# A change to a kernel

A Trainium2 kernel in raw Bass. Each change is traced through the code before it is run; then its result is given, and at the end why.

## The inputs

From the reference program:

~~~python
D_MODEL = 1024
BATCH = 1
SEQ = 2048
DEPTH = 1
D_LRU = D_MODEL // 2
D_CM = D_MODEL - D_LRU
D_MIX = D_LRU + D_CM
LRU_HEADS = 8
LRU_HEAD_DIM = D_LRU // LRU_HEADS
CM_GROUPS = 8
CONV_SHORT = 4
CONV_LONG = 31
LRU_C = 8.0
D_FF = ((8 * D_MODEL + 3 * 256 - 1) // (3 * 256)) * 256
D_IN = 2 * D_LRU + 2 * D_CM
EPS = 1e-6
kernel_name = "hymba_style_rglru_conformer_hybrid"
_drawn_inputs = setup_inputs
def setup_inputs(seed: int = 0) -> dict:
    key = jax.random.key(seed)
    ks = jax.random.split(key, 24)
    f32 = jnp.float32
    def nrm(k, shape, fan_in, scale=1.0):
        return jax.random.normal(k, shape, f32) * (scale * fan_in ** -0.5)
    def gain(k, shape):
        return 1.0 + 0.05 * jax.random.normal(k, shape, f32)
    def bias(k, shape):
        return 0.02 * jax.random.normal(k, shape, f32)
    u = jax.random.uniform(ks[9], (DEPTH, D_LRU), f32, 0.9, 0.999)
    a0 = u ** (1.0 / LRU_C)
    lru_lambda = jnp.log(a0) - jnp.log1p(-a0)
    return {
        "x": jax.random.normal(ks[0], (BATCH, SEQ, D_MODEL), f32),
        "norm_mix": gain(ks[1], (DEPTH, D_MODEL)),
        "w_in": nrm(ks[2], (DEPTH, D_MODEL, D_IN), D_MODEL),
        "conv4_w": nrm(ks[3], (DEPTH, CONV_SHORT, D_LRU), CONV_SHORT),
        "conv4_b": bias(ks[4], (DEPTH, D_LRU)),
        "gate_a_w": nrm(ks[5], (DEPTH, LRU_HEADS, LRU_HEAD_DIM, LRU_HEAD_DIM), LRU_HEAD_DIM),
        "gate_a_b": bias(ks[6], (DEPTH, D_LRU)),
        "gate_x_w": nrm(ks[7], (DEPTH, LRU_HEADS, LRU_HEAD_DIM, LRU_HEAD_DIM), LRU_HEAD_DIM),
        "gate_x_b": bias(ks[8], (DEPTH, D_LRU)),
        "lru_lambda": lru_lambda,
        "dw31_w": nrm(ks[10], (DEPTH, CONV_LONG, D_CM), CONV_LONG),
        "dw31_b": bias(ks[11], (DEPTH, D_CM)),
        "cm_ln_g": gain(ks[12], (DEPTH, D_CM)),
        "cm_ln_b": bias(ks[13], (DEPTH, D_CM)),
        "out_norm_lru": gain(ks[14], (DEPTH, D_LRU)),
        "out_norm_cm": gain(ks[15], (DEPTH, D_CM)),
        "w_out": nrm(ks[16], (DEPTH, D_MIX, D_MODEL), D_MIX, 0.5),
        "norm_ffn": gain(ks[17], (DEPTH, D_MODEL)),
        "w_gate": nrm(ks[18], (DEPTH, D_MODEL, D_FF), D_MODEL),
        "w_up": nrm(ks[19], (DEPTH, D_MODEL, D_FF), D_MODEL),
        "w_down": nrm(ks[20], (DEPTH, D_FF, D_MODEL), D_FF, 0.5),
        "norm_final": gain(ks[21], (D_MODEL,)),
    }
def setup_inputs(seed=0):
    import zlib
    import numpy as np
    out = dict(_drawn_inputs(seed))
    spreads = {}
    factors = {'gate_a_b': 8.0,
     'gate_x_b': 8.0,
     'dw31_b': 4.316,
     'cm_ln_g': 2.988,
     'cm_ln_b': 8.0,
     'out_norm_lru': 4.092,
     'out_norm_cm': 3.473,
     'norm_ffn': 3.088}
    for name, (base, spread) in spreads.items():
        noise = np.random.default_rng([zlib.crc32(name.encode()), seed]).standard_normal(out[name].shape)
        drawn = base * np.exp(spread * noise) if base else spread * noise
        out[name] = __import__('jax').numpy.asarray(drawn.astype(out[name].dtype))
    for name, factor in factors.items():
        out[name] = (out[name] * factor).astype(out[name].dtype)
    return out
~~~

## The kernel

This version passes the check below. Parts that the changes do not touch are left out, as marked.

~~~python
from contextlib import ExitStack
import concourse.bass as bass
from concourse import mybir
ALU = mybir.AluOpType
ACT = mybir.ActivationFunctionType
F32 = mybir.dt.float32
F32R = mybir.dt.float32r
BF16 = mybir.dt.bfloat16
P = 128
TILE = 512
KIB = 1024
EPS = 1e-6
LRU_C = 8.0
SCRATCH = 1024
def hybrid_block(nc, x, norm_mix, w_in, conv4_w, conv4_b, gate_a_w, gate_a_b, gate_x_w, gate_x_b,
                 lru_lambda, dw31_w, dw31_b, cm_ln_g, cm_ln_b, out_norm_lru, out_norm_cm,
                 w_out, norm_ffn, w_gate, w_up, w_down, norm_final, out):
    S, D = x.shape[1], x.shape[2]
    CH = conv4_b.shape[1]
    NJ = CH // P
    KD = D // P
    F = w_gate.shape[2]
    TAPS4, TAPS31 = conv4_w.shape[1], dw31_w.shape[1]
    HALF = 2 * TILE
    NH = S // HALF
    NS = HALF // TILE
    NT = S // P
    TPH = HALF // P
    UNITS = NH * NJ
# ... lines 30 to 33 left out
    PAD4, PAD31 = TAPS4 - 1, TAPS31 - 1
# ... lines 35 to 42 left out
    R_DW, R_DWB = 0, TAPS31
# ... lines 44 to 52 left out
    with ExitStack() as ctx:
# ... lines 54 to 56 left out
        def sem(name):
            return ctx.enter_context(nc.semaphore(name))
        h_hi = at("h_hi", [P, KD, HALF], F32R, 0)
        h_lo = at("h_lo", [P, KD, HALF], F32R, 32 * KIB)
# ... lines 61 to 68 left out
        w_hi = [at(f"w_hi{s}", [P, 2, KD, P], F32R, (64 + 16 * s) * KIB) for s in range(2)]
        w_lo = [at(f"w_lo{s}", [P, 2, KD, P], F32R, (72 + 16 * s) * KIB) for s in range(2)]
        gel = [at(f"gel{s}", [P, HALF], F32, (96 + 4 * s) * KIB) for s in range(2)]
# ... lines 72 to 79 left out
        t_hi = [at(f"t_hi{s}", [P, KD, P], F32R, (128 + 8 * s) * KIB) for s in range(2)]
        t_lo = [at(f"t_lo{s}", [P, KD, P], F32R, (132 + 8 * s) * KIB) for s in range(2)]
        uw = at("uw", [P, HALF], F32, 144 * KIB)
        su = at("su", [P, HALF], F32, 148 * KIB)
        ib = at("ib", [P, HALF], F32, 152 * KIB)
        sg = at("sg", [P, HALF], F32, 156 * KIB)
        dst = [at(f"dst{s}", [P, HALF], F32, (160 + 4 * s) * KIB) for s in range(2)]
        y_raw = [at(f"y_raw{n}", [P, KD, P], F32, o * KIB) for n, o in enumerate((90, 112, 144, 148))]
        y_hi = [at(f"y_hi{n}", [P, KD, P], F32R, o * KIB) for n, o in enumerate((104, 120, 152, 160))]
        y_lo = [at(f"y_lo{n}", [P, KD, P], F32R, o * KIB) for n, o in enumerate((96, 124, 156, 164))]
        wd_raw = at("wd_raw", [P, 2, D], F32, 144 * KIB)
        act_gate = [at(f"act_gate{n}", [P, TILE], F32, (152 + 2 * n) * KIB) for n in range(4)]
        xt = [at(f"xt{s}", [P, D], F32, (168 + 4 * s) * KIB) for s in range(3)]
        gw_raw = at("gw_raw", [P, NJ, 2, P], F32, 180 * KIB)
        xl = at("xl", [P, HALF + 32], F32, 184 * KIB)
        glu = [at(f"glu{s}", [P, HALF + 32], F32, 184 * KIB + 4224 * (1 + s)) for s in range(2)]
        x2 = at("x2", [P, TPH, D], F32, 168 * KIB)
        nd = [at(f"nd{m}", [P, NJ, TILE], F32, o * KIB) for m, o in enumerate((168, 64, 144, 64))]
        nrs = [at(f"nrs{m}", [P, TILE], F32, o * KIB) for m, o in enumerate((176, 88, 94, 88))]
        ny = [at(f"ny{m}", [P, NJ, TILE], F32, o * KIB) for m, o in enumerate((200, 72, 152, 72))]
        nsq = [at(f"nsq{m}", [P, NJ, TILE], F32, o * KIB) for m, o in enumerate((208, 80, 160, 80))]
# ... lines 101 to 119 left out
        xh = small("xh", NJ * PAD4)
        gh = small("gh", NJ * PAD31)
        hl = small("hl", NJ)
        eps = small("eps", 1)
        assert base + o <= nc.sbuf_usable_end, (base, o)
# ... lines 125 to 131 stand in the diff
        ps = [b[:, :] for b in ps]
        f32 = lambda ap: ap.bitcast(F32)
        s_par = sem("par_loaded")
        s_gw = sem("gate_weights_loaded")
        s_gmix = sem("g_row_loaded")
# ... lines 137 to 141 left out
        s_dve = sem("dve_step")
# ... lines 143 to 154 left out
        s_pair = [sem(f"pair_done{b}") for b in range(4)]
        s_free = [sem(f"pair_free{b}") for b in range(4)]
        s_tap0 = sem("tap0_done")
        s_conv4 = sem("conv4_done")
        s_chi = sem("c_hi_ready")
# ... lines 160 to 166 stand in the diff
        s_root = sem("root_ready")
        s_a = sem("a_ready")
        s_ir = sem("i_ready")
        s_ic = sem("ic_done")
        s_sic = sem("sqrt_times_ic")
# ... lines 172 to 174 left out
        s_dst = [sem(f"d_stored{s}") for s in range(2)]
        s_yst = [sem(f"y_stored{s}") for s in range(2)]
        s_nld = [sem(f"norm_loaded{m}") for m in range(S // TILE)]
        s_fold = sem("chunks_summed")
        s_mean = sem("mean_done")
        s_dc = sem("centred")
# ... lines 181 to 192 left out
        s_yswst = [sem(f"swish_stored{m}") for m in range(S // TILE)]
# ... lines 194 to 211 left out
        s_h2ld = [sem(f"h2_reloaded{st}") for st in range(NS)]
        s_x2ld = sem("x2_reloaded")
        s_fstd = sem("final_std")
        s_o = sem("out_row_ready")
# ... lines 216 to 224 stand in the diff
        CONV4_AT_LAST, SCAN_AT_LAST = 9, 11
        NORM_STEP = {2: 2, 3: 5}
        TURN_FIRST = {(1, 0, 0): 0, (1, 0, 4): 1, (1, 1, 0): 2, (1, 1, 4): 3}
        TURN_REST = {(0, 0, 1): 4, (0, 0, 5): 5, (0, 1, 1): 6, (0, 1, 5): 7}
# ... lines 229 to 231 left out
        def aux_x(g):
            return g if g < TPH else g + NS * (NJ - 1)
        def aux_g(u, st):
            return (TPH if u < NJ - 1 else NT) + NS * u + st
# ... lines 236 to 241 left out
        AUX_USES = NT + NS * UNITS
        def turned(w):
            if w < TPH:
                return t_hi[w % 2], t_lo[w % 2], slice(0, P)
            return h2_hi, h2_lo, slice((w - TPH) * P, (w - TPH + 1) * P)
        def w_out_gain(k):
            return col(k % NJ, R_ONL if k < NJ else R_ONC)
        block = ctx.enter_context(nc.Block())
        @block.sync
        def _(sp_):
# ... lines 252 to 260 left out
                load_pair_from(q, w_in_r[:, :, c0:c0 + P], w_in_r[:, :, c0 + CH:c0 + CH + P])
            def load_x(g):
                if g >= 3:
                    sp_.wait_ge(s_aux_done[1], aux_x(g - 3) + 1)
# ... lines 265 to 271 stand in the diff
                sp_.wait_ge(s_fin, u + 1)
                sp_.dma_start(y_scr[j, :, h * HALF:(h + 1) * HALF], gel[u % 2][:, :]).then_inc(s_yst[u % 2], 16)
            load_x(0)
            sp_.dma_start(g_row[:, :], norm_mix.broadcast_to([P, D])).then_inc(s_gmix, 16)
# ... lines 276 to 278 left out
            rows = [(dw31_w[0], R_DW, TAPS31), (dw31_b, R_DWB, 1), (conv4_w[0], R_C4, TAPS4), (conv4_b, R_C4B, 1),
# ... lines 280 to 284 left out
            for g, w in enumerate((gate_a_w, gate_x_w)):
# ... lines 286 to 292 left out
            def load_norm(m):
                cols = slice(m * TILE, (m + 1) * TILE)
                sp_.dma_start(nd[m][:, :, :], d_scr[:, :, cols].rearrange("j p s -> p j s")).then_inc(s_nld[m], 16)
                sp_.dma_start(ny[m][:, :, :], y_scr[:, :, cols].rearrange("j p s -> p j s")).then_inc(s_nld[m], 16)
            def store_swish(m):
                cols = slice(m * TILE, (m + 1) * TILE)
                sp_.wait_ge(s_ysw, NJ * (m + 1))
                sp_.dma_start(d_scr[:, :, cols].rearrange("j p s -> p j s"), nd[m][:, :, :]).then_inc(s_yswst[m], 16)
            def units_stored(n):
                for s in range(2):
                    sp_.wait_ge(s_dst[s], 16 * n // 2)
# ... lines 304 to 310 left out
            def load_raw(q):
                if q < PPAIRS:
                    load_pair(q)
                elif q < PPAIRS + WOQ:
                    load_w_out(q - PPAIRS)
            def load_y(w):
                if w >= 2:
                    sp_.wait_ge(s_ylo, w - 1)
                cols = slice(w * P, (w + 1) * P)
                sp_.dma_start(y_raw[yb(w)][:, 0:NJ], y_scr[:, :, cols].rearrange("j p s -> p j s")).then_inc(s_yl[w % 2], 16)
                sp_.dma_start(y_raw[yb(w)][:, NJ:KD], d_scr[:, :, cols].rearrange("j p s -> p j s")).then_inc(s_yl[w % 2], 16)
# ... lines 322 to 328 left out
            def store_h2(w):
                cols = slice(w * P, (w + 1) * P)
# ... lines 331 to 333 left out
                sp_.dma_start(hhi_scr[:, :, cols], f32(t_hi[w % 2][:, :, :])).then_inc(s_h2st[w % 2], 16)
                sp_.dma_start(hlo_scr[:, :, cols], f32(t_lo[w % 2][:, :, :])).then_inc(s_h2st[w % 2], 16)
            load_raw(2)
            load_raw(3)
            for u in range(UNITS):
# ... lines 339 to 343 left out
                elif u == UNITS - 1:
                    sp_.wait_ge(s_pair[3], PPAIRS)
# ... lines 346 to 408 left out
            for h in range(NH):
# ... lines 410 to 421 left out
                if h + 1 < NH:
                    for st in range(NS):
                        cols = slice(st * TILE, (st + 1) * TILE)
                        sp_.wait_ge(s_pair[2 * st + 1], PPAIRS + 2 * FI * (h + 1))
                        sp_.dma_start(f32(h2_hi[:, :, cols]), hhi_scr[:, :, cols]).then_inc(s_h2ld[st], 16)
                        sp_.dma_start(f32(h2_lo[:, :, cols]), hlo_scr[:, :, cols]).then_inc(s_h2ld[st], 16)
# ... lines 428 to 436 left out
        def _(pool):
# ... lines 438 to 442 left out
            g.memset(xl[:, 0:PAD4], 0.0).then_inc(s_init, 1)
            g.memset(glu[0][:, 0:PAD31], 0.0).then_inc(s_init, 1)
            g.memset(glu[1][:, 0:PAD31], 0.0).then_inc(s_init, 1)
# ... lines 446 to 452 left out
            def output(u):
                pool.wait_ge(s_h, u + 1)
                g.tensor_tensor(gel[u % 2][:, :], gel[u % 2][:, :], cv[u % 2][:, :], ALU.mult).then_inc(s_fin, 1)
            split_lo(0)
            split_lo(1)
            def gated(u):
                h, j = divmod(u, NJ)
                s = u % 2
                for st in range(NS):
                    t = glu[s][:, PAD31 + st * TILE:PAD31 + (st + 1) * TILE]
                    pool.wait_ge(s_free[2 * st], 2 * u + 1)
                    pool.wait_ge(s_free[2 * st + 1], 2 * u + 1)
                    g.tensor_tensor(t, t, sg[:, st * TILE:(st + 1) * TILE], ALU.mult).then_inc(s_glu, 1)
                halo = gh[:, j * PAD31:(j + 1) * PAD31]
                if h == 0:
                    pool.wait_ge(s_glu, (NS + 1) * u + NS)
                    g.tensor_copy(halo, glu[s][:, HALF:HALF + PAD31]).then_inc(s_glu, 1)
                else:
                    pool.wait_ge(s_conv31, u - 1)
                    g.tensor_copy(glu[s][:, 0:PAD31], halo).then_inc(s_glu, 1)
            def gated_input(u):
                pool.wait_ge(s_ir, NS * (u + 1))
                pool.wait_ge(s_clo, u + 1)
                g.tensor_tensor(cv[u % 2][:, :], cv[u % 2][:, :], ib[:, :], ALU.mult).then_inc(s_ic, 1)
            def decay(u):
                pool.wait_ge(s_te, 2 * (u + 1))
                g.tensor_scalar(uw[:, :], uw[:, :], 1.0, None, ALU.add).then_inc(s_p, 1)
                pool.wait_ge(s_p, 2 * u + 1)
                g.tensor_tensor(uw[:, :], uw[:, :], su[:, :], ALU.mult).then_inc(s_p, 1)
                pool.wait_ge(s_p, 2 * u + 2)
                g.tensor_scalar(su[:, :], uw[:, :], -2.0, None, ALU.add).then_inc(s_q, 1)
                pool.wait_ge(s_q, 2 * u + 1)
                g.tensor_tensor(su[:, :], su[:, :], uw[:, :], ALU.mult).then_inc(s_q, 1)
            def scan_input(u):
                pool.wait_ge(s_root, u + 1)
                pool.wait_ge(s_ic, u + 1)
                g.tensor_tensor(su[:, :], su[:, :], cv[u % 2][:, :], ALU.mult).then_inc(s_sic, 1)
            def fold(m, what):
                into = ny[m] if what == "lru" else nsq[m]
# ... lines 492 to 494 left out
                g.tensor_tensor(into[:, 0:2], source[:, 0:2], source[:, 2:4], ALU.add).then_inc(s_fold, 1)
                pool.wait_ge(s_fold, folded(m, what) - 1)
                g.tensor_tensor(into[:, 0], into[:, 0], into[:, 1], ALU.add).then_inc(s_fold, 1)
# ... lines 498 to 523 left out
            pool.wait_ge(s_yst[0], 16 * UNITS // 2)
# ... lines 525 to 558 left out
        def _(act):
            a = nc.scalar
            steps = [0]
            def step(ins):
                steps[0] += 1
                ins.then_inc(s_act, 1)
                act.wait_ge(s_act, steps[0])
            def split_hi(q):
                act.wait_ge(s_w[q % 2], 32 * (q // 2 + 1))
                if q >= 2:
                    act.wait_ge(s_pair[3], q - 1)
                a.copy(w_hi[q % 2][:, :, :, :], w_raw[q % 2][:, :, :, :]).then_inc(s_whi, 1)
# ... lines 571 to 574 left out
            def x_hi(g):
                i = g % TPH
                for b in range(2):
                    act.wait_ge(s_aux_done[b], aux_x(g) + 1)
                    if g == TPH and b == 0:
                        act.wait_ge(s_pair[1], PPAIRS // NH)
                    if g == TPH + TPH // 2 and b == 0:
# ... lines 582 to 592 stand in the diff
            def squares_cm(m):
                act.wait_ge(s_dc, m + 1)
                a.activation(nsq[m][:, :, :], nd[m][:, :, :], ACT.Square).then_inc(s_sq, 1)
            def norm_std(m, bank):
                act.wait_ge(s_var, m + 1)
                a.activation(nrs[m][:, :], ps[bank], ACT.Sqrt, bias=eps[:, 0:1]).then_inc(s_nstd, 1)
            def norm_rms_lru(m, bank):
                act.wait_ge(s_rm2, m + 1)
                a.activation(rms[:, 8 * m:8 * m + 8:2], ps[bank][:, 0:4], ACT.Sqrt, bias=eps[:, 0:1]).then_inc(s_rsty, 1)
            def norm_rms_cm(m, bank):
                act.wait_ge(s_rm1, m + 1)
                a.activation(rms[:, 8 * m + 1:8 * m + 8:2], ps[bank][:, 0:4], ACT.Sqrt, bias=eps[:, 0:1]).then_inc(s_rsts, 1)
            def norm_swish(m):
                act.wait_ge(s_dn, m + 1)
                for j in range(NJ):
                    a.activation(nd[m][:, j], nd[m][:, j], ACT.Silu, scale=col(j, R_LNG), bias=col(j, R_LNB)
# ... lines 609 to 611 left out
            def evacuate(u, st, first):
                s = u % 2
                cols = slice(st * TILE, (st + 1) * TILE)
                done = 2 * u + (1 if first else 2)
                act.wait_ge(s_pair[2 * st], done)
                if first:
# ... lines 618 to 639 stand in the diff
                act.wait_ge(s_free[2], 2 * u + 2)
                if h == 0:
                    step(a.copy(halo, xl[:, HALF:HALF + PAD4]))
                else:
                    step(a.copy(xl[:, 0:PAD4], halo))
# ... lines 645 to 647 left out
                a.activation(cv[u % 2][:, :], xl[:, 0:HALF], ACT.Identity, scale=col(j, R_C4), bias=col(j, R_C4B)
                             ).then_inc(s_tap0, 1)
            def gates(u):
                j = u % NJ
                for st in range(NS):
                    cols = slice(st * TILE, (st + 1) * TILE)
                    act.wait_ge(s_aux_done[0], aux_g(u, st) + 1)
                    if st == 0 and u >= 1:
                        act.wait_ge(s_h, u)
                    a.activation(uw[:, cols], ps[6], ACT.Sigmoid, bias=col(j, R_BA)).then_inc(s_rr, 1)
                    act.wait_ge(s_aux_done[1], aux_g(u, st) + 1)
                    if st == 0 and u >= 1:
                        act.wait_ge(s_ic, u)
                    a.activation(ib[:, cols], ps[7], ACT.Sigmoid, bias=col(j, R_BX)).then_inc(s_ir, 1)
            def gate_functions(u):
                j = u % NJ
                act.wait_ge(s_rr, NS * (u + 1))
                if u == 0:
                    act.wait_ge(s_rate, 3)
                a.activation(su[:, :], uw[:, :], ACT.Tanh, scale=rate[:, j:j + 1]).then_inc(s_te, 1)
                a.activation(uw[:, :], uw[:, :], ACT.Exp, scale=rate2[:, j:j + 1]).then_inc(s_te, 1)
# ... lines 669 to 672 left out
            def c_split(u):
                act.wait_ge(s_conv4, u + 1)
                if u >= 1:
                    act.wait_ge(s_aux_done[1], aux_g(u - 1, NS - 1) + 1)
                a.copy(c_hi[:, :], cv[u % 2][:, :]).then_inc(s_chi, 1)
# ... lines 678 to 690 left out
            act.wait_ge(s_gw, 16 * 4)
            a.copy(gw_hi[:, :, :, :], gw_raw[:, :, :, :]).then_inc(s_gws, 1)
            for u in range(UNITS):
                evacuate(u, 0, True)
# ... lines 695 to 706 stand in the diff
                    for g in range(TPH, TPH + 3):
                        x_std(g)
                if u == N0 + 2:
                    norm_swish(0)
# ... lines 711 to 742 left out
            def w_out_hi(n):
                q = PPAIRS + n
                act.wait_ge(s_w[q % 2], 32 * (q // 2 + 1))
                if n == 0:
                    act.wait_ge(s_pair[3], PPAIRS)
                for e in range(2):
                    ins = a.activation(wo_hi[:, 2 * n + e], w_raw[q % 2][:, e].rearrange("p k c -> p (k c)"),
                                       ACT.Copy, scale=w_out_gain(2 * n + e))
                ins.then_inc(s_whi, 1)
            def y_split(w):
# ... lines 753 to 755 left out
                a.copy(y_hi[yb(w)][:, :, :], y_raw[yb(w)][:, :, :]).then_inc(s_yhi, 1)
            w_out_hi(0)
            w_out_hi(1)
            gates(UNITS - 1)
            act.wait_ge(s_fin, UNITS - 1)
            y_split(0)
            gate_functions(UNITS - 1)
            w_out_hi(2)
            w_out_hi(3)
            squares_lru(1)
            y_split(1)
            squares_cm(1)
            root(UNITS - 1)
# ... lines 769 to 775 stand in the diff
                if used is not None:
                    act.wait_ge(s_pair[3], used)
                a.copy(wf_hi[b][:, :, :, :], w_raw[b][:, :, :, :]).then_inc(s_whi, 1)
            def down_hi(loaded, used):
# ... lines 780 to 782 left out
                a.copy(wd_hi[:, :, :], wd_raw[:, :, :]).then_inc(s_wdhi, 1)
            def h2_hi(w):
                hi, _, cols = turned(w)
                if w == 0:
                    act.wait_ge(s_wlo, PPAIRS + WOQ)
                elif 2 <= w < TPH:
                    act.wait_ge(s_h2st[w % 2], 32 * (w // 2))
                elif w == TPH:
                    act.wait_ge(s_yswst[3], 16)
                for b in range(2):
                    act.wait_ge(s_tr[b], w + 1)
                    a.copy(hi[:, 4 * b:4 * b + 4, cols],
                           ps[6 + b].rearrange("p (k s) -> p k s", k=4)).then_inc(s_h2hi, 1)
# ... lines 796 to 826 left out
            def gate_and_hidden(h, i, more):
                for b in range(2):
                    pairs = PPAIRS + 2 * FI * h + b + 1
                    for st in range(NS):
                        n = 2 * b + st
                        act.wait_ge(s_pair[2 * st], pairs + 2 * i)
                        a.activation(act_gate[n][:, :], ps[2 * st], ACT.Silu).then_inc(s_free[2 * st], 1)
                        act.wait_ge(s_free[2 * st + 1], pairs + 2 * i)
                        if n % 2 == 0:
                            act.wait_ge(s_out[3], NT + 4 * FI * h + 4 * i)
                        a.copy(f_hi[b][:, st * TILE:(st + 1) * TILE], act_gate[n][:, :]).then_inc(s_fhi, 1)
# ... lines 838 to 856 left out
        def _(dve):
            v = nc.vector
            steps = [0]
            def step(ins):
                steps[0] += 1
                ins.then_inc(s_dve, 1)
                dve.wait_ge(s_dve, steps[0])
            def x_norm(g):
# ... lines 865 to 868 left out
                v.scalar_tensor_tensor(out=xt[g % 3][:, :], in0=xt[g % 3][:, :], scalar=rstd[:, g:g + 1],
                                       in1=g_row[:, :], op0=ALU.mult, op1=ALU.mult).then_inc(s_xn, 1)
            def x_lo(g):
                i = g % TPH
                for b in range(2):
                    dve.wait_ge(s_hhi, 2 * g + b + 1)
                    cols = slice(i * P, (i + 1) * P)
                    v.tensor_tensor(h_lo[:, 4 * b:4 * b + 4, cols], ps[6 + b].rearrange("p (k s) -> p k s", k=4),
                                    f32(h_hi[:, 4 * b:4 * b + 4, cols]), ALU.subtract).then_inc(s_hlo, 1)
            def parameters():
                dve.wait_ge(s_part, 1)
                v.tensor_copy(par[:, :], ps[3][:, 0:NJ * NR]).then_inc(s_parc, 1)
# ... lines 881 to 884 left out
            def decay_rate():
# ... lines 886 to 901 left out
                v.tensor_scalar(rate[:, :], poly[:, :], LRU_C / 2, None, ALU.mult).then_inc(s_rate, 1)
                v.tensor_scalar(rate2[:, :], poly[:, :], -LRU_C, None, ALU.mult).then_inc(s_rate, 1)
# ... lines 904 to 918 left out
            def norm_centre(m, bank):
                dve.wait_ge(s_mean, m + 1)
                v.tensor_tensor(nd[m][:, :, :], nd[m][:, :, :], ps[bank][:, None, :].broadcast_to([P, NJ, TILE]),
                                ALU.subtract).then_inc(s_dc, 1)
            def norm_scale(m):
# ... lines 924 to 926 left out
                v.tensor_tensor(nd[m][:, :, :], nd[m][:, :, :], nrs[m][:, None, :].broadcast_to([P, NJ, TILE]),
                                ALU.mult).then_inc(s_dn, 1)
            def norm_rms(m):
                dve.wait_ge(s_rsty, m + 1)
                dve.wait_ge(s_rsts, m + 1)
                v.reciprocal(rms[:, 8 * m:8 * m + 8], rms[:, 8 * m:8 * m + 8]).then_inc(s_rms, 1)
            def conv4(u):
                s, j = u % 2, u % NJ
                dve.wait_ge(s_tap0, u + 1)
                for k in range(1, TAPS4):
                    ins = v.scalar_tensor_tensor(out=cv[s][:, :], in0=xl[:, k:k + HALF], scalar=col(j, R_C4 + k),
                                                 in1=cv[s][:, :], op0=ALU.mult, op1=ALU.add)
                    if k == TAPS4 - 1:
                        ins.then_inc(s_conv4, 1)
                    else:
                        step(ins)
            def scan(u):
# ... lines 944 to 949 left out
                v.tensor_tensor_scan(cv[s][:, :], uw[:, :], su[:, :], 0.0 if h == 0 else hl[:, j:j + 1],
                                     ALU.mult, ALU.add).then_inc(s_h, 1)
                if h == 0:
                    dve.wait_ge(s_h, u + 1)
                    v.tensor_copy(hl[:, j:j + 1], cv[s][:, HALF - 1:HALF]).then_inc(s_hl, 1)
            def w_out_lo(n):
                q = PPAIRS + n
                dve.wait_ge(s_whi, q + 1)
                for e in range(2):
                    k = 2 * n + e
                    ins = v.scalar_tensor_tensor(out=wo_lo[:, k], in0=w_raw[q % 2][:, e].rearrange("p k c -> p (k c)"),
                                                 scalar=w_out_gain(k), in1=f32(wo_hi[:, k]),
                                                 op0=ALU.mult, op1=ALU.subtract)
                ins.then_inc(s_wlo, 1)
            def add_row(w):
                if w == 4:
                    norm_rms(1)
                if w % 4 == 0:
                    dve.wait_ge(s_rms, w // 4 + 1)
                dve.wait_ge(s_xr[w % 4], 16 * (w // 4 + 1))
                row = x2[:, w % TPH]
                for group in range(2):
                    for dh in range(2):
                        e = 2 * group + dh
                        cols = slice(dh * TILE, (dh + 1) * TILE)
                        dve.wait_ge(s_out[e], w + 1)
                        if group:
                            dve.wait_ge(s_outf[dh], w + 1)
                        v.scalar_tensor_tensor(out=row[:, cols], in0=ps[e],
                                               scalar=rms[:, 2 * w + group:2 * w + group + 1],
                                               in1=row[:, cols], op0=ALU.mult, op1=ALU.add).then_inc(s_outf[e], 1)
# ... lines 981 to 989 stand in the diff
                                x_norm(TPH + g)
                            if place == X_LO_AT[g]:
                                x_lo(TPH + g)
                    if place == {NJ - 1: CONV4_AT_X, UNITS - 1: CONV4_AT_LAST}.get(u, CONV4_AT):
                        conv4(u)
                    if place == CENTRE_AT and u == N0:
# ... lines 996 to 1004 stand in the diff
                        w_out_lo(W_OUT_AT.index(place))
# ... lines 1006 to 1026 stand in the diff
                conv31(u)
            scan(UNITS - 1)
            def h2_lo(w):
                i = w % TPH
                hi, lo, cols = turned(w)
                for b in range(2):
                    dve.wait_ge(s_h2hi, 2 * w + b + 1)
                    v.tensor_tensor(lo[:, 4 * b:4 * b + 4, cols], ps[6 + b].rearrange("p (k s) -> p k s", k=4),
                                    f32(hi[:, 4 * b:4 * b + 4, cols]), ALU.subtract).then_inc(s_h2lo, 1)
            for w in range(NT):
                i, g = w % TPH, w
                if w:
                    add_row(w)
# ... lines 1040 to 1050 left out
                v.scalar_tensor_tensor(out=hn[w % 2][:, :], in0=x2[:, i], scalar=rstd[:, w:w + 1], in1=g_row[:, :],
                                       op0=ALU.mult, op1=ALU.mult).then_inc(s_hn, 1)
                for m, first in NORM_STEP.items():
# ... lines 1054 to 1057 left out
                    if w - first == 4:
                        norm_rms(m)
            h2_lo(NT - 1)
            def hidden(h, i):
                for b in range(2):
                    pairs = PPAIRS + 2 * FI * h + b + 1
                    for st in range(NS):
                        n = 2 * b + st
                        done = 4 * FI * h + n + 1
                        dve.wait_ge(s_free[2 * st], pairs + 2 * i)
                        dve.wait_ge(s_pair[2 * st + 1], pairs + 2 * i)
                        v.tensor_tensor(act_gate[n][:, :], act_gate[n][:, :], ps[2 * st + 1], ALU.mult
                                        ).then_inc(s_free[2 * st + 1], 1)
                        dve.wait_ge(s_fhi, done + 4 * i)
                        v.tensor_tensor(f_lo[b][:, st * TILE:(st + 1) * TILE], act_gate[n][:, :],
                                        f32(f_hi[b][:, st * TILE:(st + 1) * TILE]), ALU.subtract
                                        ).then_inc(s_flo, 1)
            def down_sum(h, i, e):
# ... lines 1076 to 1083 left out
                v.tensor_tensor(x2[:, t, dh * TILE:(dh + 1) * TILE], x2[:, t, dh * TILE:(dh + 1) * TILE],
                                ps[4 + bank], ALU.add).then_inc(s_outf[bank], 1)
            def final_row(h, t):
# ... lines 1087 to 1093 left out
                v.scalar_tensor_tensor(out=hn[n % 2][:, :], in0=x2[:, t], scalar=rstd[:, t:t + 1], in1=gfin[:, :],
                                       op0=ALU.mult, op1=ALU.mult).then_inc(s_o, 1)
# ... lines 1096 to 1106 left out
        def _(pe):
            def product(bank, lhs, rhs, chunks, start=True, stop=True, before=None):
                for n, c in enumerate(chunks):
                    if before:
                        before(c)
                    first, last = start and n == 0, stop and n == len(chunks) - 1
                    pe.matmul(bank, lhs[0](c), rhs[0](c), start=first, stop=False)
# ... lines 1114 to 1119 stand in the diff
                    if tile_ready:
                        tile_ready(st)
                    for e in range(2):
                        if used is not None:
                            pe.wait_ge(s_free[2 * st + e], used)
                        product(ps[2 * st + e],
                                (lambda k: whi[:, e, k], lambda k: wlo[:, e, k]),
                                (lambda k: hhi[:, k, cols], lambda k: hlo[:, k, cols]),
                                range(KD), before=turn and (lambda k: turn(st, e, k))).then_inc(s_pair[2 * st + e], 1)
            def turn_x(g):
                pe.wait_ge(s_xn, g + 1)
                for b in range(2):
                    free_aux(b, aux_x(g))
                    for k in range(4):
                        c = (4 * b + k) * P
                        mm = pe.transpose(ps[6 + b][:, k * P:(k + 1) * P], xt[g % 3][:, c:c + P], ident[:, :])
                    mm.then_inc(s_aux_done[b], 1)
            def free_aux(b, use):
                turned = sum(aux_x(g) < use for g in range(NT))
                gates = sum(aux_g(u, st) < use for u in range(UNITS) for st in range(NS))
                if turned:
                    pe.wait_ge(s_hlo, 2 * (turned - 1) + b + 1)
                if gates:
                    pe.wait_ge(s_rr if b == 0 else s_ir, gates)
# ... lines 1144 to 1151 left out
            def norm_rows(m, what, bank, done):
                tile, chunks = summed(m, what)
                for j in range(chunks):
                    mm = pe.matmul(ps[bank], mean_w[:, :], tile[:, j], start=j == 0, stop=j == chunks - 1)
                mm.then_inc(done, 1)
            def norm_columns(m, what, bank, done):
                tile, chunks = summed(m, what)
                for t in range(TILE // P):
                    for j in range(chunks):
                        mm = pe.matmul(ps[bank][:, t:t + 1], tile[:, j, t * P:(t + 1) * P], mean_w[:, 0:1],
# ... lines 1162 to 1174 left out
            for j in range(NJ):
                mm = pe.transpose(ps[3][:, j * NR:(j + 1) * NR], par_rows[0:NR, j * P:(j + 1) * P], ident[0:NR, 0:NR])
# ... lines 1177 to 1179 left out
            def project(q):
                h, r = divmod(q, 2 * NJ)
                pe.wait_ge(s_wlo, q + 1)
                def tiles(st):
                    pe.wait_ge(s_hlo, 2 * (h * TPH + (st + 1) * TILE // P))
                    if q == 0 and st == 1:
                        pe.wait_ge(s_parc, 1)
                def turn(st, e, k):
                    if q % 2 == 1 and q > 1 and (st, e, k) == GATES_REST:
                        gates_tile(q // 2 - 1, 1)
                    if q in (2 * N0 + 2, 2 * N0 + 4) and (st, e, k) == NORM_BETWEEN:
                        pe.wait_ge(s_rr, NS * (q // 2 - 1))
                        pe.wait_ge(s_ir, NS * (q // 2 - 1))
                        if q == 2 * N0 + 2:
                            norm_mean(0, 6)
                        else:
                            norm_var(0, 7)
                            norm_sums_lru(0, 6)
                    if r == 0 and (st, e, k) in TURN_REST:
# ... lines 1199 to 1205 stand in the diff
                    pe.wait_ge(s_gws, 2)
                if u == N0:
                    pe.wait_ge(s_dc, 1)
                if u == N0 + 1:
                    pe.wait_ge(s_rsty, 1)
# ... lines 1211 to 1213 left out
            def gates_tile(u, st):
                j = u % NJ
                cols = slice(st * TILE, (st + 1) * TILE)
                for e in range(2):
                    free_aux(e, aux_g(u, st))
                    product(ps[6 + e], (lambda c: gw_hi[:, j, e], lambda c: gw_lo[:, j, e]),
                            (lambda c: c_hi[:, cols], lambda c: c_lo[:, cols]), range(1)
                            ).then_inc(s_aux_done[e], 1)
            for u in range(UNITS):
# ... lines 1223 to 1227 left out
            pe.wait_ge(s_rr, NS * (UNITS - 1))
            norm_sums_cm(0, 6)
            gates_ready(UNITS - 1)
            for st in range(NS):
                gates_tile(UNITS - 1, st)
            def turn_h2(w):
                pe.wait_ge(s_hn, w + 1)
                for b in range(2):
# ... lines 1236 to 1239 left out
                    for k in range(4):
                        c = (4 * b + k) * P
                        mm = pe.transpose(ps[6 + b][:, k * P:(k + 1) * P], hn[w % 2][:, c:c + P], ident[:, :])
                    mm.then_inc(s_tr[b], 1)
            free_aux(0, AUX_USES)
            norm_mean(1, 6)
            for b in range(4):
# ... lines 1247 to 1257 stand in the diff
                        norm_var(m, 5)
                    if w - first == 3:
                        pe.wait_ge(s_nstd, m + 1)
                        norm_sums_lru(m, 5)
# ... lines 1262 to 1264 left out
            for w in range(NT):
                b = yb(w)
                pe.wait_ge(s_ylo, w + 1)
                for group in range(2):
                    if group:
# ... lines 1270 to 1275 stand in the diff
                        if w:
                            pe.wait_ge(s_outf[e], w)
                        product(ps[e],
                                (lambda k: y_hi[b][:, k], lambda k: y_lo[b][:, k]),
                                (lambda k: wo_hi[:, k, cols], lambda k: wo_lo[:, k, cols]),
                                range(group * NJ, (group + 1) * NJ)).then_inc(s_out[e], 1)
                if w == 0:
                    free_aux(1, AUX_USES)
                    norm_sums_lru(1, 7)
                    pe.wait_ge(s_dc, 2)
# ... lines 1286 to 1292 left out
            def last_tiles(st):
                pe.wait_ge(s_h2lo, 2 * (TPH + (st + 1) * TILE // P))
                for e in range(2):
                    pe.wait_ge(s_outf[2 * st + e], NT)
            def iteration(h, i, first=False):
                for b in range(2):
                    pe.wait_ge(s_wlo, Q0 + 2 * FI * h + b + 1 + 2 * i)
                    if first and b == 0:
                        pair(wf_hi[b], wf_lo[b], h2_hi, h2_lo, PPAIRS, last_tiles, last_rows)
                    else:
                        pair(wf_hi[b], wf_lo[b], h2_hi, h2_lo, PPAIRS + 2 * FI * h + b + 2 * i)
                pe.wait_ge(s_wdlo, FI * h + 1 + i)
                for t0 in range(0, TPH, 2):
                    for c in range(2):
# ... lines 1307 to 1310 left out
                        for e in range(4):
                            t, dh = t0 + e // 2, e % 2
                            rows, cols = slice(t * P, (t + 1) * P), slice(dh * TILE, (dh + 1) * TILE)
                            if c == 0:
                                pe.wait_ge(s_outf[e], NT + 4 * FI * h + t0 // 2 + 4 * i)
                            mm = product(ps[4 + e], (lambda n: f_hi[n][:, rows], lambda n: f_lo[n][:, rows]),
                                         (lambda n: wd_hi[:, n, cols], lambda n: wd_lo[:, n, cols]),
# ... lines 1318 to 1347 left out
~~~

## The check

Each version is built for the chip and then run in the instruction-level simulator with its race detector on. The run must end, and the outputs must be finite and agree with the reference within bounds. A version can fail by a data race, a semaphore race, a deadlock, NaN or inf, wrong values, a read of memory that it has not written, or a refusal by the build. The simulator fills memory that was never written with NaN and refuses most reads of bytes that still belong to an earlier tile. The race detector takes semaphore waits and drains, with what follows from them, as order. Queue order serves between TensorE's matmuls and transposes, except in the row-tile case below; on another engine it does not order a compute instruction's write after an earlier compute instruction's read, whatever the distance. It also counts as data races, when nothing orders them, two engines on one PSUM bank and 32-partition quadrant, reads included; two matmuls from different row tiles of one tiling mode into one bank and quadrant; and two Pool instructions in which different Q7 cores both read or both write the same 16 partitions, the cores being counted from each operand's start partition. A wait on an engine's compute instruction covers its earlier compute instructions. Most reads of SBUF or PSUM bytes last written under another tensor's name are refused, padding included.

## Change 1, to the kernel above

~~~diff
--- before.py
+++ after.py
@@ -125,7 +125,9 @@
         par_rows = hn[0]
         def col(j, r):
             return par[:, j * NR + r:j * NR + r + 1]
-        ps = [ctx.enter_context(nc.psum_tensor(f"ps{b}", [P, TILE], F32)) for b in range(4)]
+        ps = [ctx.enter_context(nc.psum_tensor(f"ps{b}", [P, TILE], F32)) for b in range(2)]
+        acc2 = ctx.enter_context(nc.psum_tensor("acc2", [P, HALF], F32))
+        ps += [acc2[:, 0:TILE], acc2[:, TILE:HALF]]
         acc = ctx.enter_context(nc.psum_tensor("acc", [P, HALF], F32))
         ps += [acc[:, 0:TILE], acc[:, TILE:HALF]]
         ps += [ctx.enter_context(nc.psum_tensor(f"ps{b}", [P, TILE], F32)) for b in (6, 7)]
@@ -160,7 +162,6 @@
         s_clo = sem("c_lo_ready")
         s_glu = sem("glu_done")
         s_conv31 = sem("conv31_done")
-        s_dcopy = sem("d_copied")
         s_te = sem("tanh_and_exp_ready")
         s_p = sem("one_minus_a_ready")
         s_q = sem("a2_minus_one_ready")
@@ -216,9 +217,10 @@
         s_ost = [sem(f"out_stored{n}") for n in range(2)]
         HALVES = (1, 0)
         N0 = NJ + 1
+        TAP_ORDER = list(range(TAPS31))
         CONV4_AT, CENTRE_AT, LATE_AT = 19, 16, 27
         W_OUT_AT = (12, 14, 17, 19)
-        CENTRE_AT_LAST, ROW0_AT = 16, 24
+        CENTRE_AT_LAST = 16
         CONV4_AT_X = 18
         X_NORM_AT = (7, 8, 9, 10, 12, 13, 14, 15)
         X_LO_AT = (9, 10, 11, 12, 14, 15, 16, 17)
@@ -265,7 +267,7 @@
                 sp_.dma_start(xt[g % 3][:, :], xr[g]).then_inc(s_x[g % 3], 16)
             def store_d(u):
                 h, j = divmod(u, NJ)
-                sp_.wait_ge(s_dcopy, u + 1)
+                sp_.wait_ge(s_conv31, u + 1)
                 sp_.dma_start(d_scr[j, :, h * HALF:(h + 1) * HALF], dst[u % 2][:, :]).then_inc(s_dst[u % 2], 16)
             def store_y(u):
                 h, j = divmod(u, NJ)
@@ -582,11 +584,6 @@
                         act.wait_ge(s_pair[3], PPAIRS // NH)
                     a.copy(h_hi[:, 4 * b:4 * b + 4, i * P:(i + 1) * P],
                            ps[6 + b].rearrange("p (k s) -> p k s", k=4)).then_inc(s_hhi, 1)
-            def copy_d(u):
-                act.wait_ge(s_conv31, u + 1)
-                if u >= 2:
-                    act.wait_ge(s_dst[u % 2], 16 * (u // 2))
-                a.copy(dst[u % 2][:, :], acc[:, :]).then_inc(s_dcopy, 1)
             def squares_lru(m):
                 act.wait_ge(s_nld[m], 32)
                 a.activation(ny[m][:, :, :], ny[m][:, :, :], ACT.Square).then_inc(s_sqy, 1)
@@ -618,22 +615,22 @@
                     if st == 0 and u >= 2:
                         act.wait_ge(s_conv31, u - 1)
                         act.wait_ge(s_glu, (NS + 1) * (u - 1))
-                    a.copy(glu[s][:, PAD31 + st * TILE:PAD31 + (st + 1) * TILE], ps[2 * st]).then_inc(s_free[2 * st], 1)
+                    a.copy(glu[s][:, PAD31 + st * TILE:PAD31 + (st + 1) * TILE], ps[0]).then_inc(s_free[2 * st], 1)
                 else:
                     if st == 0 and u >= 1:
                         act.wait_ge(s_conv4, u)
-                    a.copy(xl[:, PAD4 + st * TILE:PAD4 + (st + 1) * TILE], ps[2 * st]).then_inc(s_free[2 * st], 1)
+                    a.copy(xl[:, PAD4 + st * TILE:PAD4 + (st + 1) * TILE], ps[0]).then_inc(s_free[2 * st], 1)
                     if st == NS - 1:
                         tap0(u)
                 act.wait_ge(s_pair[2 * st + 1], done)
                 if first:
                     if u >= 1:
                         act.wait_ge(s_glu, (NS + 1) * (u - 1) + st + 1)
-                    a.activation(sg[:, cols], ps[2 * st + 1], ACT.Sigmoid).then_inc(s_free[2 * st + 1], 1)
+                    a.activation(sg[:, cols], ps[1], ACT.Sigmoid).then_inc(s_free[2 * st + 1], 1)
                 else:
                     if st == 0 and u >= 2:
                         act.wait_ge(s_yst[s], 16 * (u // 2))
-                    a.activation(gel[s][:, cols], ps[2 * st + 1], ACT.Gelu_apprx_tanh).then_inc(s_free[2 * st + 1], 1)
+                    a.activation(gel[s][:, cols], ps[1], ACT.Gelu_apprx_tanh).then_inc(s_free[2 * st + 1], 1)
             def tap0(u):
                 h, j = divmod(u, NJ)
                 halo = xh[:, j * PAD4:(j + 1) * PAD4]
@@ -695,12 +692,7 @@
                 evacuate(u, 1, True)
                 if 2 * u + 2 < PPAIRS:
                     split_hi(2 * u + 2)
-                if u >= NJ:
-                    gates(u - 1)
-                    gate_functions(u - 1)
-                    copy_d(u - 1)
-                elif u >= 1:
-                    copy_d(u - 1)
+                if u >= 1:
                     gates(u - 1)
                     gate_functions(u - 1)
                 if u == NJ - 1:
@@ -769,7 +761,6 @@
             y_split(2)
             norm_rms_lru(1, 7)
             norm_std(1, 6)
-            copy_d(UNITS - 1)
             Q0 = PPAIRS + WOQ
             def ffn_hi(b, loaded, used):
                 act.wait_ge(s_w[b], loaded)
@@ -981,9 +972,8 @@
             def conv31(u):
                 j = u % NJ
                 t = glu[u % 2]
-                last = 0
-                for k in range(TAPS31):
-                    place = k
+                last = [0, 0]
+                for place, k in enumerate(TAP_ORDER):
                     if u == NJ - 1:
                         for g in range(TPH):
                             if place == X_NORM_AT[g]:
@@ -996,9 +986,6 @@
                         norm_centre(0, 6)
                     if u == UNITS - 1 and place == SCAN_AT_LAST:
                         scan(u - 1)
-                    if u == UNITS - 1 and place == ROW0_AT:
-                        norm_rms(0)
-                        add_row(0)
                     if u == UNITS - 1 and place == CENTRE_AT_LAST:
                         norm_centre(1, 6)
                     if u == UNITS - 1 and place in W_OUT_AT:
@@ -1006,21 +993,30 @@
                     if place == LATE_AT:
                         if u == N0 + 1:
                             norm_scale(0)
+                    e = k % 2
+                    sum_ = (acc, acc2)[e]
                     if k == 0:
                         dve.wait_ge(s_glu, (NS + 1) * (u + 1))
                         if u >= 1:
-                            dve.wait_ge(s_dcopy, u)
-                        ins = v.tensor_scalar(acc[:, :], t[:, 0:HALF], col(j, R_DW), col(j, R_DWB), ALU.mult, ALU.add)
+                            dve.wait_ge(s_conv31, u)
+                        ins = v.tensor_scalar(sum_[:, :], t[:, 0:HALF], col(j, R_DW), col(j, R_DWB), ALU.mult, ALU.add)
+                    elif k == 1:
+                        ins = v.tensor_scalar(sum_[:, :], t[:, 1:1 + HALF], col(j, R_DW + 1), None, ALU.mult)
                     else:
-                        dve.wait_ge(s_dve, last)
-                        ins = v.scalar_tensor_tensor(out=acc[:, :], in0=t[:, k:k + HALF], scalar=col(j, R_DW + k),
-                                                     in1=acc[:, :], op0=ALU.mult, op1=ALU.add)
-                    if k == TAPS31 - 1:
-                        ins.then_inc(s_conv31, 1)
-                    else:
-                        steps[0] += 1
-                        last = steps[0]
-                        ins.then_inc(s_dve, 1)
+                        dve.wait_ge(s_dve, last[e])
+                        if k == TAPS31 - 2 and u >= 2:
+                            dve.wait_ge(s_dst[u % 2], 16 * (u // 2))
+                        into = dst[u % 2] if k == TAPS31 - 2 else sum_
+                        ins = v.scalar_tensor_tensor(out=into[:, :], in0=t[:, k:k + HALF], scalar=col(j, R_DW + k),
+                                                     in1=sum_[:, :], op0=ALU.mult, op1=ALU.add)
+                    steps[0] += 1
+                    last[e] = steps[0]
+                    ins.then_inc(s_dve, 1)
+                dve.wait_ge(s_dve, max(last))
+                v.tensor_tensor(dst[u % 2][:, :], dst[u % 2][:, :], acc[:, :], ALU.add).then_inc(s_conv31, 1)
+                if u == UNITS - 1:
+                    norm_rms(0)
+                    add_row(0)
                 if u >= 1 and u < UNITS - 1:
                     scan(u - 1)
             for u in range(UNITS):
@@ -1114,6 +1110,20 @@
                     pe.matmul(bank, lhs[0](c), rhs[1](c), start=False, stop=False)
                     mm = pe.matmul(bank, lhs[1](c), rhs[0](c), start=False, stop=last)
                 return mm
+            def mixer_pair(q, tile_ready, turn):
+                whi, wlo = w_hi[q % 2], w_lo[q % 2]
+                for st in range(NS):
+                    cols = slice(st * TILE, (st + 1) * TILE)
+                    if tile_ready:
+                        tile_ready(st)
+                    for e in range(2):
+                        if st == 1:
+                            pe.wait_ge(s_free[e], q + 1)
+                        elif q:
+                            pe.wait_ge(s_free[2 + e], q)
+                        product(ps[e], (lambda k: whi[:, e, k], lambda k: wlo[:, e, k]),
+                                (lambda k: h_hi[:, k, cols], lambda k: h_lo[:, k, cols]),
+                                range(KD), before=lambda k: turn(st, e, k)).then_inc(s_pair[2 * st + e], 1)
             def pair(whi, wlo, hhi, hlo, used, tile_ready=None, turn=None):
                 for st in range(NS):
                     cols = slice(st * TILE, (st + 1) * TILE)
@@ -1199,7 +1209,7 @@
                         turn_x(h * TPH + TURN_REST[st, e, k])
                     if r == 2 * NJ - 1 and h + 1 < NH and (st, e, k) in TURN_FIRST:
                         turn_x((h + 1) * TPH + TURN_FIRST[st, e, k])
-                pair(w_hi[q % 2], w_lo[q % 2], h_hi, h_lo, q if q else None, tiles if r == 0 else None, turn)
+                mixer_pair(q, tiles if r == 0 else None, turn)
             def gates_ready(u):
                 pe.wait_ge(s_clo, u + 1)
                 if u == 0:
@@ -1247,11 +1257,11 @@
                 pe.wait_ge(s_free[b], PPAIRS)
             def norm_steps(w):
                 if w == NORM_STEP[2] + 1:
-                    pe.wait_ge(s_dcopy, UNITS)
+                    pe.wait_ge(s_conv31, UNITS)
                     norm_sums_cm(1, 5)
                 for m, first in NORM_STEP.items():
                     if w - first == 1:
-                        pe.wait_ge(*((s_dcopy, UNITS) if m == 2 else (s_dc, 3)))
+                        pe.wait_ge(*((s_conv31, UNITS) if m == 2 else (s_dc, 3)))
                         norm_mean(m, 4)
                     if w - first == 2:
                         pe.wait_ge(s_rsts, m)
@@ -1270,6 +1280,8 @@
                         norm_steps(w)
                     if w == 0:
                         pe.wait_ge(s_wlo, PPAIRS + WOQ // 2 * (group + 1))
+                        if group:
+                            pe.wait_ge(s_conv31, UNITS)
                     for dh in range(2):
                         e = 2 * group + dh
                         cols = slice(dh * TILE, (dh + 1) * TILE)
~~~

### Trace

1. Hunks in order.
 - PSUM: ps0 and ps1 stay single banks. `acc2` (two banks) becomes ps[2], ps[3]; `acc` stays ps[4], ps[5].
 - `s_dcopy` and `copy_d` go. `store_d`, `norm_steps` and group 1 of the output product wait on `s_conv31`.
 - `TAP_ORDER` is added; `ROW0_AT` goes.
 - `evacuate` reads ps[0] and ps[1] for both tiles.
 - The ACT loop runs gates(u-1) and gate_functions(u-1) for every u>=1.
 - `conv31`: even taps go to acc, odd taps to acc2, tap 29 to `dst`, then a closing add; `norm_rms(0)` and `add_row(0)` follow it.
 - `mixer_pair` replaces `pair` in `project`.

2. PSUM space: two single banks, two doubles and ps6, ps7 make 2+2+2+2 = 8 banks, all of PSUM. `HALF` is 1024 fp32, so each double is 4 KiB and each `ps` slice one bank. No growth.

3. Bank turnover in `mixer_pair`.
 - q=0: st=0 has no wait; st=1 waits s_free[0]>=1 and s_free[1]>=1, the first evacuation of tile 0.
 - q=1: st=0 waits s_free[2]>=1 and s_free[3]>=1; st=1 waits s_free[0]>=2.
 - q=15: st=0 needs 15, st=1 needs 16.
 - Each s_free counts once per pair, and ACT reads ps[0] only after `s_pair[2 * st]` reaches `done`. No product overwrites an unread bank.

4. The 31 taps. k=0 starts acc, k=1 starts acc2, k=29 is odd and reads acc2 into dst, k=30 ends acc. `last[e]` holds the previous step of the same parity, so each read-modify-write waits for its own predecessor. Steps of `conv4` raise the same counter but are recorded in order. The closing add waits for max(last), which is tap 30, and that covers tap 29 on the same engine.

5. Does unit u+1 overwrite acc or acc2 under an outstanding read? k=0 waits `s_conv31, u` (the value for the earlier unit), raised by the add that read acc; acc2's last reader precedes that add. k=1 follows k=0's wait, so both banks are covered.

6. dst. Stores of unit u-2 read dst[u%2]. Before tap 29, DVE waits s_dst[u%2] >= 16*(u//2): u=2 gives 16, u=7 gives 48, three stores. This replaces the wait inside `copy_d`. The store waits s_conv31>=u+1, raised by the final write.

7. Is ps[3], which holds the transposed parameters, free when k=1 of unit 0 writes acc2? DVE reads it in `parameters` (s_parc). k=0 waited s_glu>=3, which needs s_free[2]>=1, hence s_pair[2]>=1, and PE passed `pe.wait_ge(s_parc, 1)` before tile 1 of q=0. The chain orders it.

8. Operands: the taps and the closing add each take one PSUM tensor, within the Trainium skill's PSUM rule of one PSUM input per VectorE instruction. All are fp32. Tap 1 uses a single op, like `decay`.

9. Tail. ps[2] and ps[3] are first written by the output product in group 1 at w=0, after s_conv31>=8. ps[4] and ps[5] are written by norms after the same value. `add_row(0)` needs s_out; its PE producers need w_out_lo (places 12 to 19 of the last unit) and s_conv31, all raised before add_row(0) in DVE order. norm_mean(1,6) feeds place 16 and PE issues it before the product. No cycle.

10. Deadlock, since PE now waits on ACT in mid-pair. Within q=2u+1, tile 1 needs s_free[0]>=2u+2, i.e. evacuate(u,0,False). ACT puts gates(u-1) before it, and that needs gates_tile(u-1,1), issued at GATES_REST in the same q. If GATES_REST lay in tile 1, both would stall.
 Its value is left out, but q=7 bounds it: turn_x(8) at (1,0,0) has use 14 and waits s_rr>=6, which needs gates_tile(2,1). The passing order therefore has GATES_REST at or before (1,0,0). Any tile-0 place is safe; only exactly (1,0,0) would hang, and there turn_x(8) would stand right behind the gate tile.

11. The same question for NORM_BETWEEN in q=12 and q=14. norm_swish(0) at u=7 needs norm_std(0), which the shown start of the u=7 iteration lacks, so it stands in u=6's tail. It waits on norm_var(0,7) from q=14. In tile 1 that would come after s_free[0]>=15, i.e. after evacuate(7,0,True), behind norm_std: a cycle. In tile 0, of the `s_free` counts, PE needs only s_free[2]>=14 and s_free[3]>=14, already behind ACT. The place is on an omitted line, so this stays open.

12. The x turns. In q=7, turn_x(8) follows s_free[0]>=8, and in q=8 turn_x(12) follows s_free[2]>=8. Evacuating tile 0 before x_hi(8), and tile 1 before x_hi(12), makes both run. Those ACT calls are left out too. In q=0 the turns 4 to 7 are all in tile 0, before any new wait.

13. Gelu evacuation of tile 0 waits s_yst, from scan(u-2) at the end of conv31(u-1). PE q=2u+1, e=1 now inherits that. For u=4, conv31(3) needs turns only up to q=8; for u=7, conv31(6) needs norm_var at q=14. Each lies before q=2u+1, so this chain ends.

14. Weighing: the printed lines order every new access. The riskiest is acc2 over the projection and parameter banks, closed by the s_parc chain, `dve.wait_ge(s_conv31, u)` and PE's `pe.wait_ge(s_conv31, UNITS)`. What remains is a hang if an omitted placement sits in tile 1. No printed line forces that, so a pass is forecast, with deadlock the main alternative.

Verdict before the run: it passes the check (chance of passing: 64 in 100).

### Result

The version passed the check. It also gave the right result on a Trainium2 chip.

## Why change 1 passed

A near version deadlocked:

~~~text
DeadlockException: Deadlock detected!
simulate(): machine quiescent with 14 timeline(s) still parked — deadlock:
  Core 0: DVE waits for ACT, ACT waits for DVE.
  The program has branches, so an instruction said to be still to come may never run.
  Core 0: DVE is stuck at I-2504 (TensorTensor, kernel.py:1038): even_taps_copied (Sem140) is 3 and must be >= 4. ACT I-1318 (TensorCopy, kernel.py:597) would add 1, but comes 9 instructions after I-1305, where ACT is stuck; 4 more instructions would add to it.
[cut]
~~~

From that version to this one (the hunks that bear on the fault; 6 others are left out):

~~~diff
--- before.py
+++ after.py
@@ -591,9 +585,4 @@
                     a.copy(h_hi[:, 4 * b:4 * b + 4, i * P:(i + 1) * P],
                            ps[6 + b].rearrange("p (k s) -> p k s", k=4)).then_inc(s_hhi, 1)
-            def copy_d(u):
-                act.wait_ge(s_even, u + 1)
-                if u >= 2:
-                    act.wait_ge(s_dst[u % 2], 16 * (u // 2))
-                a.copy(dst[u % 2][:, :], acc[:, :]).then_inc(s_dcopy, 1)
             def squares_lru(m):
                 act.wait_ge(s_nld[m], 32)
@@ -704,10 +693,5 @@
                 if 2 * u + 2 < PPAIRS:
                     split_hi(2 * u + 2)
-                if u >= NJ:
-                    gates(u - 1)
-                    gate_functions(u - 1)
-                    copy_d(u - 1)
-                elif u >= 1:
-                    copy_d(u - 1)
+                if u >= 1:
                     gates(u - 1)
                     gate_functions(u - 1)
@@ -1016,25 +999,20 @@
                         dve.wait_ge(s_glu, (NS + 1) * (u + 1))
                         if u >= 1:
-                            dve.wait_ge(s_dcopy, u)
+                            dve.wait_ge(s_conv31, u)
                         ins = v.tensor_scalar(sum_[:, :], t[:, 0:HALF], col(j, R_DW), col(j, R_DWB), ALU.mult, ALU.add)
                     elif k == 1:
-                        if u >= 1:
-                            dve.wait_ge(s_dadd, u)
                         ins = v.tensor_scalar(sum_[:, :], t[:, 1:1 + HALF], col(j, R_DW + 1), None, ALU.mult)
                     else:
                         dve.wait_ge(s_dve, last[e])
-                        ins = v.scalar_tensor_tensor(out=sum_[:, :], in0=t[:, k:k + HALF], scalar=col(j, R_DW + k),
+                        if k == TAPS31 - 2 and u >= 2:
+                            dve.wait_ge(s_dst[u % 2], 16 * (u // 2))
+                        into = dst[u % 2] if k == TAPS31 - 2 else sum_
+                        ins = v.scalar_tensor_tensor(out=into[:, :], in0=t[:, k:k + HALF], scalar=col(j, R_DW + k),
                                                      in1=sum_[:, :], op0=ALU.mult, op1=ALU.add)
-                    if k == TAPS31 - 1:
-                        ins.then_inc(s_even, 1)
-                    elif place == TAPS31 - 1:
-                        ins.then_inc(s_conv31, 1)
-                    else:
-                        steps[0] += 1
-                        last[e] = steps[0]
-                        ins.then_inc(s_dve, 1)
-                dve.wait_ge(s_conv31, u + 1)
-                dve.wait_ge(s_dcopy, u + 1)
-                v.tensor_tensor(dst[u % 2][:, :], dst[u % 2][:, :], acc2[:, :], ALU.add).then_inc(s_dadd, 1)
+                    steps[0] += 1
+                    last[e] = steps[0]
+                    ins.then_inc(s_dve, 1)
+                dve.wait_ge(s_dve, max(last))
+                v.tensor_tensor(dst[u % 2][:, :], dst[u % 2][:, :], acc[:, :], ALU.add).then_inc(s_conv31, 1)
                 if u == UNITS - 1:
                     norm_rms(0)
~~~

The easiest break is the end of `conv31(u)`, where the partial sums join before `scan(u - 1)` is issued. Here `into = dst[u % 2] if k == TAPS31 - 2 else sum_` lets VectorE write the odd sum itself. `dve.wait_ge(s_dve, max(last))` then waits only for VectorE's own taps. The other wait, `dve.wait_ge(s_dst[u % 2], 16 * (u // 2))`, concerns unit u-2, already complete on VectorE.

The near version had `dve.wait_ge(s_dcopy, u + 1)` there, met by ACT's `copy_d(u)` in its next unit. The message has 3 with 4 needed, so u=3. For units 0 to 2 ACT ran `copy_d(u - 1)` before the gates. At u=4=NJ it took the `u >= NJ` branch: `gates(3)` came first, with `act.wait_ge(s_h, u)` needing 3. That third scan is `scan(2)`, queued behind VectorE's blocked add. I-1305 is likely this wait; the message does not name its semaphore.

The original kernel has the same ACT order, but VectorE waited `dve.wait_ge(s_dcopy, u)` only at k=0 of the next unit, after `scan(u - 1)`. The deciding rule comes from the code: an in-order engine must not wait on work that needs its own later instruction.

The trace in hindsight. The forecast was right. Steps 4 to 6 decided it: taps, closing add and store waits need only earlier work. Recounted: aux_x(8) is 8+6=14, with six gate uses before it; q=15 needs 15, then 16; u=7 needs 48 on `s_dst`.

The trace listed `copy_d` as removed but did not isolate the join with ACT as the main risk; step 13 followed only the `s_yst` chain through `scan`. Steps 10, 11 and 12 rested on left-out placements: GATES_REST, NORM_BETWEEN and the ACT calls. The pass settles those hang doubts for this version.

To carry over. When a change moves a cross-engine wait to the end of a loop body, list what the same engine issues after it, here `scan(u - 1)`. Then check whether the other engine needs that before its signal, in each branch of its loop order.
